# A change to a kernel

A Trainium2 kernel in raw Bass. Each change is traced through the code before it is run; then its result is given, and at the end why.

## The inputs

From the reference program:

~~~python
D_MODEL = 2048
BATCH = 1
SEQ = 256
DEPTH = 1
DEC_BATCH = 8
DEC_SEQ = 1
PAST_LEN = 2048
PAGE_SIZE = 128
N_META = 16
S5_WIDTH = D_MODEL // 2
S5_GROUP_CH = 16
S5_GROUPS = S5_WIDTH // S5_GROUP_CH
S5_STATE = 64
HG_WIDTH = D_MODEL - S5_WIDTH
HG_HEAD_DIM = 128
HG_HEADS = HG_WIDTH // HG_HEAD_DIM
HG_CHUNK = 64
IN_WIDTH = S5_WIDTH + 4 * HG_WIDTH
N_EXPERT_GROUPS = 4
EXPERTS_PER_GROUP = 8
N_EXPERTS = N_EXPERT_GROUPS * EXPERTS_PER_GROUP
EXPERT_TOP_K = 2
EXPERT_HIDDEN = D_MODEL // 4
EPS = 1e-6
kernel_name = "hymba_s5_hgrn2_hmoe_step"
~~~

The reference program's inputs, by name, type and shape:

~~~text
x_prompt: float32 [1, 256, 2048]
x_sample: float32 [8, 1, 2048]
state_s5_re: float32 [1, 8, 64, 64]
state_s5_im: float32 [1, 8, 64, 64]
state_hgrn: float32 [1, 8, 8, 128, 128]
meta_tokens: float32 [16, 2048]
norm_mix: float32 [1, 2048]
w_in: float32 [1, 2048, 5120]
s5_A_re: float32 [1, 64, 64]
s5_A_im: float32 [1, 64, 64]
s5_log_step: float32 [1, 64]
s5_B_re: float32 [1, 64, 64, 16]
s5_B_im: float32 [1, 64, 64, 16]
s5_C_re: float32 [1, 64, 16, 64]
s5_C_im: float32 [1, 64, 16, 64]
s5_D: float32 [1, 1024]
s5_w_glu: float32 [1, 1024, 1024]
s5_b_glu: float32 [1, 1024]
s5_out_gain: float32 [1, 1024]
hg_lb_logits: float32 [2, 1024]
hg_out_gain: float32 [1, 1024]
w_out: float32 [1, 2048, 2048]
norm_ffn: float32 [1, 2048]
w_coarse: float32 [1, 2048, 4]
b_coarse: float32 [1, 4]
w_fine: float32 [1, 2048, 32]
b_fine: float32 [1, 32]
w_gate: float32 [1, 32, 2048, 512]
w_up: float32 [1, 32, 2048, 512]
w_down: float32 [1, 32, 512, 2048]
norm_final: float32 [2048]
~~~

## The kernel

This version passes the check below. Parts that the changes do not touch are left out, as marked.

~~~python
import math
from contextlib import ExitStack
import concourse.bass as bass
from concourse import mybir
F32 = mybir.dt.float32
I32 = mybir.dt.int32
U32 = mybir.dt.uint32
U8 = mybir.dt.uint8
ALU = mybir.AluOpType
ACT = mybir.ActivationFunctionType
AX = mybir.AxisListType
P = 128
# ... lines 13 to 17 left out
BIG = 1024.0
# ... lines 19 to 30 left out
def hymba_step(nc, t):
    SEQ, D = t["x_prompt"].shape[1:]
    NS = t["x_sample"].shape[0]
    NM = t["meta_tokens"].shape[0]
# ... lines 35 to 40 stand in the diff
    N5 = W5 // P
    NJ = G5 * P5 // P
    HG = t["hg_out_gain"].shape[1]
    NH = HG // P
    NE, _, FH = t["w_gate"].shape[1:]
    NG = t["w_coarse"].shape[2]
    EG = NE // NG
    KF = FH // P
    CB = 256
    CAP = 64
# ... lines 51 to 54 left out
    with ctx:
        def sb(name, shape, dt=F32):
# ... lines 57 to 63 left out
        ident = sb("ident", [P, P])
        ones = sb("ones", [P, P])
        upper = sb("upper", [P, P])
        vecs = sb("vecs", [P, 80])
# ... lines 68 to 90 left out
        uT, gT = c(N5, T), c(NH, T)
        gT_at, x1_at = N5 * T, c.at
        qT, GT, kT = c(NH, T), c(NH, T), c(NH, T)
        xnT_at = c.at
        xnT = c(KD, T)
        tab_at = c.at
        turn_table = c(2, NJ, 33)
        rest_at = c.at
        c = Carver(arena, rest_at)
# ... lines 100 to 106 stand in the diff
        Braw, BP = [c(NJ, C5), c(NJ, C5)], [c(N5, P), c(N5, P)]
        Craw, CP = [c(N5, P5), c(N5, P5)], [c(N5, 2, P5), c(N5, 2, P5)]
# ... lines 109 to 127 left out
        vrow, h0row, r5 = c(P), c(2, 2, P), c(12, P)
        assert c.at <= x1_at
        xraw = Carver(arena, x1_at)(3, D)
# ... lines 131 to 133 left out
        BT, CT = [c(N5, P), c(N5, P)], [c(N5, P), c(N5, P)]
# ... lines 135 to 161 left out
        xgT = [c(KD, CAP), c(KD, CAP)]
        sg, up, hh = c(FH), c(FH), c(FH)
        hT = c(KF, CAP)
        lg, c8, e8, pick, f8 = c(3, NG + NE), c(3, 8), c(3, NG), c(3, NG, EG), c(3, EG)
        OH0, OH1, Mr = c(3, NE), c(3, NE), c(3, NE)
        assert c.at <= x1_at
# ... lines 168 to 174 stand in the diff
        bias36 = c(NG + NE)
        tid, valid, pgi, dv, w0, w1, grp, e0, e1 = (c(3) for _ in range(9))
        ohg = c(3, NG)
        iota32, slotid = c(NE), c(CAP)
# ... lines 179 to 186 left out
        idx_dst = [sb(f"idx_dst{i}", [CAP, 1], U32) for i in range(2)]
# ... lines 188 to 190 left out
        PB = [ctx.enter_context(nc.psum_tensor(f"bank{i}", [P, 512], F32)) for i in range(8)]
# ... lines 192 to 194 left out
        V_MIX, V_FFN, V_D, V_BGLU, V_G5, V_LB0, V_LB1, V_GH = 0, KD, 32, 40, 48, 56, 64, 72
        def sems(names):
            return [sem(n) for n in names.split()]
        x_loaded = [sem(f"x_loaded{i}") for i in range(3)]
        vec_loaded, s5_loaded, bc_loaded, wr_loaded = sems("vec_loaded s5_loaded bc_loaded wr_loaded")
        slot_loaded = [sem(f"slot_loaded{i}") for i in range(6)]
        pool_consts, dve_consts, act_step, dve_step, pool_step = sems("pool_consts dve_consts act_step dve_step pool_step")
        x_rms, xn_made, xt_done, xt_copied, vec_t, vec_copied = sems("x_rms xn_made xt_done xt_copied vec_t vec_copied")
        lb_in, lb_exp = sems("lb_in lb_exp")
        s5_exp_in, s5_exp, s5_sin_in, s5_sin, s5r_ready = sems("s5_exp_in s5_exp s5_sin_in s5_sin s5r_ready")
        par_t, par_copied, ang_ready, table_ready = sems("par_t par_copied ang_ready table_ready")
        mat_ready, mat_t, mat_copied = sems("mat_ready mat_t mat_copied")
        proj_done, proj_read, v_summed, g_done, g_read, silu_done = sems(
            "proj_done proj_read v_summed g_done g_read silu_done")
        bu_done, bu_read, turn_ready, turn_used = sems("bu_done bu_read turn_ready turn_used")
        h_ready, h_used, y_done, y5_ready, fin_copied = sems("h_ready h_used y_done y5_ready fin_copied")
        gelu_done, k_ready, lnf_done, G_ready = sems("gelu_done k_ready lnf_done G_ready")
        diff_ready, exp_ready, qk_ready, att_done, att_read = sems("diff_ready exp_ready qk_ready att_done att_read")
        kgt_done, kgt_copied, st_done, st_ready, o_done, o_copied = sems("kgt_done kgt_copied st_done st_ready o_done o_copied")
# ... lines 214 to 216 left out
        S0_decayed, v_stored, v_spread, S1_ready, os_done = sems("S0_decayed v_stored v_spread S1_ready os_done")
        os_copied, os_turned, samp_copied = sems("os_copied os_turned samp_copied")
        glu_done, glu_read, y5g_ready, sq_ready, ss_done, rt_ready, yT_ready = sems(
            "glu_done glu_read y5g_ready sq_ready ss_done rt_ready yT_ready")
        banks_clear, rstd_ready, spread_done, spread_read = sems("banks_clear rstd_ready spread_done spread_read")
        fin_t, fin_read, fin_stored = sems("fin_t fin_read fin_stored")
        x_again, out_done, x1_ready = sems("x_again out_done x1_ready")
        squares_ready, r_sum, r_rms, x1_stored, xt2_done, xt2_copied = sems(
# ... lines 225 to 232 stand in the diff
        moe_done, gfin_loaded, ysum_done, f_rms, out_ready, out_stored = sems(
            "moe_done gfin_loaded ysum_done f_rms out_ready out_stored")
        yrow_loaded = [sem(f"yrow_loaded{i}") for i in range(3)]
        ysum_pool, rstd_last, out_ready_pool = sems("ysum_pool rstd_last out_ready_pool")
        PART_AT = {"u": 0, "q": W5, "f": W5 + HG, "v": W5 + 2 * HG, "g": W5 + 3 * HG}
        NB = W5 // CB
        STEPS = [(part, m) for part in "ufqv" for m in range(NB)]
        NW, NO = len(STEPS), D // CB
# ... lines 241 to 250 left out
        for j in range(NJ):
            at = EIGHTHS * NB + j * EIGHTHS * (NW - NB) // NJ
            S5_TILES[divmod(at, EIGHTHS)] = j
# ... lines 254 to 259 stand in the diff
        CHUNKS = ((0, P), (P, P), (2 * P, LAST))
# ... lines 261 to 284 left out
        def _(sp):
            def load_gate_up(e, q):
                w = t["w_gate"] if q % 2 == 0 else t["w_up"]
                half = D // 2
                src = w[0][bass.ds(e, 1), (q // 2) * half:(q // 2 + 1) * half, :]
                sp.dma_start(slot(MOE_SLOT[q], KD // 2), src.rearrange("a (k p) n -> p (a k) n", p=P)) \
                    .then_inc(slot_loaded[MOE_SLOT[q]], 16)
            def load_down(e, s):
                half = FH // 2
                src = t["w_down"][0][bass.ds(e, 1), (s - 4) * half:(s - 3) * half, :]
                sp.dma_start(slot(s, KF // 2), src.rearrange("a (k p) n -> p (a k) n", p=P)) \
                    .then_inc(slot_loaded[s], 16)
            def pre_load(n):
# ... lines 298 to 305 left out
                if n < OUT_AT:
                    part, m = STEPS[n] if n < NW else HEAD_BLOCKS[n - NW][:2]
                    if part == "glu":
                        src = t["s5_w_glu"][0, :, m * 2 * CB:(m + 1) * 2 * CB]
                    else:
                        c0 = PART_AT[part] + m * CB
                        src = t["w_in"][0, :, c0:c0 + CB]
                else:
                    o = n - OUT_AT
# ... lines 315 to 323 stand in the diff
                if b >= 3:
                    sp.wait_ge(os_done, b - 2)
                    sp.wait_ge(S0_stored[b % 3], 16 * (b // 3))
                else:
                    sp.wait_ge(y5_ready, N5)
                    sp.wait_ge(v_summed, NB)
                sp.dma_start(S0[b % 3], t["state_hgrn"][0, b].rearrange("h k v -> k h v")).then_inc(S0_loaded[b % 3], 16)
            def spread_v(b):
                if b:
                    sp.wait_ge(S1_ready, b)
                sp.dma_start(vk, v_dram[b:b + 1, :].broadcast_to([P, HG])).then_inc(v_spread, 16)
            sp.wait_ge(v_summed, NB)
            sp.dma_start(v_dram, v_tok[LAST:TT[2], 2, :]).then_inc(v_stored, 16)
# ... lines 337 to 353 left out
            for tile in range(3):
                for at, rows in token_rows(tile):
                    sp.dma_start(x1[at:at + rows.shape[0], tile, :], rows).then_inc(x_again, 16)
# ... lines 357 to 377 left out
            for tile in range(3):
                sp.dma_start(x1_dram[tile * P:tile * P + TT[tile], :], x1[0:TT[tile], tile, :]).then_inc(x1_stored, 16)
            sp.wait_ge(logit_done, 1)
# ... lines 381 to 392 stand in the diff
                    sp.dma_start(y[0:P - NM, :], x1[NM:P, 0, :]).then_inc(out_stored, 16)
# ... lines 394 to 401 left out
            for b in range(2):
# ... lines 403 to 412 stand in the diff
            for z, name in enumerate(("state_s5_re", "state_s5_im")):
                src = t[name][0].rearrange("(h b) (j g) p -> h b j (g p)", g=2, h=2)
                for half in range(2):
                    act.dma_start(h0row[:, z, half, :], src[half].rearrange("b j n -> (b j) n")).then_inc(s5_loaded, 16)
            step = Chain(act, act_step)
            def token_rms(src, scratch, tile, signal):
                n = TT[tile]
                s = token_stats[0:n, tile:tile + 1]
                step.link(nc.scalar.activation(scratch[0:n, :], src[0:n, tile, :], ACT.Square, accum_out=s))
# ... lines 422 to 428 stand in the diff
                act.dma_start(Braw[z], t[bn][0].rearrange("(j g) p c -> (g p) j c", g=2)).then_inc(bc_loaded, 16)
                act.dma_start(Craw[z], t[cn][0].rearrange("(i g) c p -> (g c) i p", g=8)).then_inc(bc_loaded, 16)
            act.dma_start(bias36[:, 0:NG], t["b_coarse"].broadcast_to([P, NG])).then_inc(wr_loaded, 16)
            act.dma_start(bias36[:, NG:NG + NE], t["b_fine"].broadcast_to([P, NE])).then_inc(wr_loaded, 16)
# ... lines 433 to 441 left out
            def evac(n, b):
# ... lines 443 to 449 stand in the diff
                    ins = nc.scalar.activation(GT[:, i, :], bank[:, 0:T], ACT.Sigmoid)
                elif part == "q":
                    ins = nc.scalar.activation(qT[:, i, :], bank[:, 0:T], ACT.Copy, scale=float(P) ** -0.5)
                elif b == 0:
                    ins = nc.scalar.activation(v_tok[:, 0:2, m * CB:(m + 1) * CB],
                                               bank[:, 0:2 * CB].rearrange("p (a n) -> p a n", a=2), ACT.Copy)
# ... lines 456 to 460 left out
                ins.then_inc(proj_read, 1)
            def keep_last(j):
                act.wait_ge(h_ready, j + 1)
                nc.scalar.activation(fin[:, :, :, j], Hst[j % NHST][:, :, TP - 1:T], ACT.Copy).then_inc(fin_copied, 1)
            for n in range(NW):
# ... lines 466 to 469 left out
                if STEPS[n] == ("f", 0):
                    act.wait_ge(xt_done, 12)
# ... lines 472 to 482 left out
            act.wait_ge(y5_ready, N5)
            nc.scalar.activation(uT, uT, ACT.Gelu_apprx_tanh).then_inc(gelu_done, 1)
# ... lines 485 to 504 left out
            for h in range(NH):
                b = h % 2
                act.wait_ge(glu_done, h + 1)
                nc.scalar.activation(sgT[:, h, :], PB[2][:, 0:T], ACT.Sigmoid,
                                     bias=vecs[:, V_BGLU + h:V_BGLU + h + 1]).then_inc(glu_read, 1)
# ... lines 510 to 515 left out
                else:
                    act.wait_ge(g_read, NH)
                    nc.scalar.activation(gT, gT, ACT.Silu).then_inc(silu_done, 1)
                    for i in range(N5):
                        act.wait_ge(y5g_ready, i + 1)
                        nc.scalar.activation(sgT[:, i, :], uT[:, i, :], ACT.Square).then_inc(sq_ready, 1)
# ... lines 522 to 537 left out
            for z, (pn, sn) in enumerate((("s5_re_prompt", "s5_re_sample"), ("s5_im_prompt", "s5_im_sample"))):
                act.dma_start(t[pn][0, 0].rearrange("(j g) p -> j (g p)", g=2), fin_rows[0:NJ, z, 0, :]).then_inc(fin_stored, 16)
                rows = t[sn][0].rearrange("b (j g) p -> (b j) (g p)", g=2)
                act.dma_start(rows[0:2 * NJ], fin_rows[NJ:3 * NJ, z, 0, :]).then_inc(fin_stored, 16)
                act.dma_start(rows[2 * NJ:5 * NJ], fin_rows[0:3 * NJ, z, 1, :]).then_inc(fin_stored, 16)
                act.dma_start(rows[5 * NJ:8 * NJ], fin_rows[0:3 * NJ, z, 2, :]).then_inc(fin_stored, 16)
# ... lines 544 to 563 left out
            def round_act(R):
                with act.Fori(0, NE // 2) as i:
                    for b in range(2):
# ... lines 567 to 569 left out
                        nc.scalar.activation(sg[0:CAP, :], PB[b][0:CAP, :], ACT.Silu, scale=rcol[b][:, 0:1])
                        nc.scalar.activation(up[0:CAP, :], PB[b][CAP:P, :], ACT.Copy).then_inc(act_ready, 1)
                        act.wait_ge(down_done, x * 2 + 2)
                        act.wait_ge(rows_free, x + 1)
                        for cc in range(4):
                            ins = nc.scalar.activation(yout[b][0:CAP, cc * 512:(cc + 1) * 512],
# ... lines 576 to 582 stand in the diff
                s = token_stats[0:n, tile:tile + 1]
                step.link(nc.scalar.activation(ynorm[0:n, :], x1[0:n, tile, :], ACT.Square, accum_out=s))
                nc.scalar.activation(s, s, ACT.Sqrt, bias=eps_col[0:n, :], scale=1.0 / D).then_inc(f_rms, 1)
        @block.gpsimd
        def _(pool):
            def made(ins):
                ins.then_inc(pool_consts, 1)
            made(pool.memset(ident[:, :], 0.0))
# ... lines 591 to 623 left out
            for h in range(NH):
                b = h % 2
                if h == 1:
                    pool.wait_ge(h_ready, NJ)
# ... lines 628 to 640 left out
            pool.engine_nop().then_inc(rows_free, 1)
            pool.engine_nop().then_inc(rows_free, 1)
            pool.wait_ge(x1_stored, 48)
            last_token, last_row = pool.to_reg(T - 1), pool.to_reg(2 * T - 1)
            def gather(g, p):
                pool.wait_ge(idx_ready, g + 1)
# ... lines 647 to 650 left out
            def round_rows(R):
                if not is_first(R):
                    pool.wait_ge(tr_done, R * (NE + 1) + 1)
                gather(R * (NE + 1), 0)
                with pool.Fori(0, NE // 2) as i:
                    for b in range(2):
                        x = i * 2 + (R * NE + b)
                        g = i * 2 + (R * (NE + 1) + b + 1)
                        pool.wait_ge(tr_done, g)
# ... lines 660 to 666 left out
                        pool.sem_inc(rows_free, 1)
# ... lines 668 to 670 left out
            def add_rows(tile):
                n = TT[tile]
                pool.wait_ge(yrow_loaded[tile], 32)
                xt = x1[0:n, tile, cols]
                step.link(pool.tensor_tensor(xt, xt, yrow[2 * tile][0:n, cols], ALU.add))
                pool.tensor_tensor(xt, xt, yrow[2 * tile + 1][0:n, cols], ALU.add).then_inc(ysum_pool, 1)
            def norm_rows(i, tile):
                n = TT[tile]
                pool.wait_ge(rstd_last, i + 1)
                xt = x1[0:n, tile, cols]
                step.link(pool.tensor_tensor(xt, xt, gfin[0:n, cols], ALU.mult))
# ... lines 682 to 712 stand in the diff
                    ins = pe.matmul(bank[at:at + TT[2], 0:CB], lhs[k][:, 2 * P:T], w[:, k, :], start=(k < 4), stop=(k >= KD - 4),
                                    tile_position=(0, at))
                return ins
            def project(n, eighth_work):
                part, _ = STEPS[n]
                s = n % PRE_SLOTS
                w = slot(s, KD)
                pe.wait_ge(slot_loaded[s], 16 * (n // PRE_SLOTS + 1))
                if n == 0:
# ... lines 722 to 730 stand in the diff
                                if k % 4 == 0:
                                    eighth_work(tile * 4 + k // 4)
                                ins = pe.matmul(bank[:, tile * CB:(tile + 1) * CB], xnT[:, k, tile * P:(tile + 1) * P],
                                                w[:, k, :], start=(k == 0), stop=(k == KD - 1))
                    elif part == "v":
                        ins = last_tile(bank, [xnT[:, k] for k in range(KD)], w)
                    else:
                        for k in range(KD):
                            if k % 4 == 0:
                                eighth_work(b * 4 + k // 4)
# ... lines 741 to 766 stand in the diff
                    pe.wait_ge(s5r_ready, 1)
                    pe.wait_ge(vec_copied, 1)
                    for q, row in enumerate((3, 5, 8, 9, 6, 7)):
                        ins = pe.transpose(PB[7][:, P + q * NJ:P + (q + 1) * NJ], r5[0:NJ, row, :], ident[0:NJ, 0:NJ])
# ... lines 771 to 776 left out
                else:
                    pe.wait_ge(mat_ready, n)
                    pe.wait_ge(par_copied, 2)
                    for z in range(2):
                        for q in range(2):
                            bank = PB[4 + 2 * z + q]
                            if n == 2:
                                pe.wait_ge(mat_copied, 2 * z + q + 1)
                            for a in range(4):
                                i = 4 * q + a
                                src = BP[z][:, i, :] if n == 1 else CP[z][:, i].rearrange("p a b -> p (a b)")
                                ins = pe.transpose(bank[:, a * P:(a + 1) * P], src, ident[:, :])
                            ins.then_inc(mat_t, 1)
            for n in range(NW):
                def between(q):
                    if (n, q) in PARAMETERS_AT:
# ... lines 793 to 803 stand in the diff
                if ks[0] == 0:
# ... lines 805 to 807 left out
                for k in ks:
                    ins = pe.matmul(PB[2][:, 0:T], slot(s, KD)[:, k, (i % 2) * P:(i % 2 + 1) * P], xnT[:, k, :],
                                    start=(k == 0), stop=(k == KD - 1))
                if ks[-1] == KD - 1:
                    ins.then_inc(g_done, 1)
            def sum_y5(i):
                pe.wait_ge(sq_ready, i + 1)
                ins = pe.matmul(PB[2][:, 0:T], ones[:, :], sgT[:, i, :], start=(i == 0), stop=(i == N5 - 1))
                if i == N5 - 1:
                    ins.then_inc(ss_done, 1)
            def sum_head(h):
                pe.wait_ge(o_copied, h + 1)
                pe.wait_ge(kgt_copied, NH)
                ins = pe.matmul(PB[7][0:NH, 0:TP], one_of_eight[:, NH - 1 - h:2 * NH - 1 - h], qT[:, h, 0:TP],
# ... lines 822 to 830 stand in the diff
            pe.wait_ge(v_summed, NB)
            for h in range(NH):
                b = h % 2
                cols = slice(h * P, (h + 1) * P)
# ... lines 835 to 849 left out
                for l in range(8):
# ... lines 851 to 853 left out
                    bank = PB[4 + l % 2]
# ... lines 855 to 888 left out
                for half in range(2):
                    for a in range(4):
                        ins = pe.matmul(PB[half][32 * a:32 * a + NS, 0:P], q_own[:, 4 * half + a, h, :],
                                        S0[h % 3][:, 4 * half + a, :], start=(h == 0), stop=(h == NS - 1),
                                        tile_position=(0, 32 * a))
# ... lines 894 to 897 left out
            for hd in range(NH):
                half, a = hd // 4, hd % 4
                rows = slice(32 * a, 32 * a + NS)
# ... lines 901 to 908 left out
            pe.wait_ge(sq_ready, N5 + 1)
# ... lines 910 to 933 left out
            def logits_of(o):
                for kk in range(2):
# ... lines 936 to 939 left out
                    ins = pe.matmul(PB[6][64 * kk:64 * kk + NG + NE, 0:T], wr[:, k, :], xn2T[:, k, :], start=(k < 2), stop=(k >= KD - 2),
                                    tile_position=(0, 64 * kk))
                if o == NO - 1:
                    ins.then_inc(part_logits, 1)
            for o in range(NO):
# ... lines 945 to 947 left out
                for b in range(2):
                    unit = 2 * o + b
# ... lines 950 to 953 left out
                    if unit >= 4:
                        pe.wait_ge(x1_ready, unit - 3)
# ... lines 956 to 980 left out
            pe.nop().then_inc(tr_done, 1)
            def list_of(g, e):
                pe.wait_ge(oh_ready, g + 1)
# ... lines 984 to 986 left out
                ins.then_inc(list_done, 1)
            def turn_64(out, rows, waits):
                eye = ident[0:CAP, 0:CAP]
                return pe.matmul(out, rows, eye, start=True, stop=True) if waits else pe.transpose(out, rows, eye)
            def transpose_rows(p):
                for k in range(KD):
                    ins = turn_64(PB[4 + k // 8][:, (k % 8) * CAP:(k % 8 + 1) * CAP], xg[p][0:CAP, k * P:(k + 1) * P], k == 0)
                ins.then_inc(tr_done, 1)
            def round_pe(R):
# ... lines 996 to 1002 stand in the diff
                transpose_rows(0)
                with pe.Fori(0, NE // 2) as i:
# ... lines 1005 to 1011 stand in the diff
                            sg_, su_ = MOE_SLOT[2 * half], MOE_SLOT[2 * half + 1]
                            pe.wait_ge(slot_loaded[sg_], x * 16 + 16 * (FILLS[sg_] + 1))
                            pe.wait_ge(slot_loaded[su_], x * 16 + 16 * (FILLS[su_] + 1))
                            for k in range(KD // 2):
                                kk = half * (KD // 2) + k
                                for at, s in ((0, sg_), (CAP, su_)):
                                    ins = pe.matmul(PB[b][at:at + CAP, :], xgT[b][:, kk, :], slot(s, KD // 2)[:, k, :],
                                                    start=(kk == 0), stop=(kk == KD - 1))
# ... lines 1020 to 1043 left out
        def _(dve):
            step = Chain(dve, dve_step)
            TS, TTo, STT = nc.vector.tensor_scalar, nc.vector.tensor_tensor, nc.vector.scalar_tensor_tensor
            nc.vector.memset(ones[:, :], 1.0)
# ... lines 1048 to 1073 stand in the diff
            TTo(lb_tmp[:, 1, :], vecs[:, V_LB1:V_LB1 + 8], lb_tmp[:, 2, :], ALU.subtract).then_inc(lb_in, 1)
            R = [r5[0:NJ, q, :] for q in range(12)]
            two = [r.rearrange("p (a b) -> p a b", a=2) for r in R]
            stepc = R[2][:, 2:4].unsqueeze(2).broadcast_to([NJ, 2, P5])
# ... lines 1078 to 1089 left out
            TS(R[5], R[5], PI_BELOW, -PI_BELOW, ALU.min, ALU.max).then_inc(s5_sin_in, 1)
# ... lines 1091 to 1154 left out
            TS(ang_sin, ang_sin, 0.5, -0.5, ALU.min, ALU.max).then_inc(ang_ready, 1)
# ... lines 1156 to 1158 left out
            TS(ang_cos, ang_cos, 0.5, -0.5, ALU.min, ALU.max).then_inc(ang_ready, 1)
            fr, fi = (sc5[:, q, :].unsqueeze(2).broadcast_to([P, NJ, C5]) for q in (4, 5))
            for z in range(2):
# ... lines 1162 to 1165 left out
                for g in range(2):
                    rows = slice(64 * g, 64 * g + 64)
# ... lines 1168 to 1181 left out
            def make_k(h):
                dve.wait_ge(proj_read, 4 * NB)
                step.link(TS(GT[:, h, :], GT[:, h, :], one_minus_lb[:, h:h + 1], lb[:, h:h + 1], ALU.mult, ALU.add))
                step.add(nc.vector.tensor_copy(fs[:, h, :], GT[:, h, TP:T]))
                TS(kT[:, h, :], GT[:, h, :], -1.0, 1.0, ALU.mult, ALU.add).then_inc(k_ready, 1)
# ... lines 1187 to 1192 left out
            def add_v_parts(n):
                m = STEPS[n][1]
                dve.wait_ge(proj_read, 2 * n + 2)
                v = v_part[0:TT[2]]
                step.link(TTo(v[:, 0:2, :], v[:, 0:2, :], v[:, 2:4, :], ALU.add))
                TTo(v_tok[0:TT[2], 2, m * CB:(m + 1) * CB], v[:, 0, :], v[:, 1, :], ALU.add).then_inc(v_summed, 1)
# ... lines 1199 to 1210 stand in the diff
                step.add(TTo(M1[:, 0], re[:, 0:TP], cos, ALU.mult))
                step.add(TTo(M1[:, 1], im[:, 0:TP], cos, ALU.mult))
                step.add(TTo(M2[:, 0], im[:, 0:TP], sin, ALU.mult))
                step.add(TTo(M2[:, 1], re[:, 0:TP], sin, ALU.mult))
                step.add(TTo(hst[:, 0, TP:T], re[:, TP:T], Zs[:, 0, :, j], ALU.add))
                TTo(hst[:, 1, TP:T], im[:, TP:T], Zs[:, 1, :, j], ALU.add).then_inc(bu_read, 1)
# ... lines 1217 to 1219 left out
                for z in range(2):
                    step.add(nc.vector.tensor_tensor_scan(Gs[:, z], sc5[:, 0, j:j + 1].broadcast_to([P, TP]), Wt[:, z], 0.0,
# ... lines 1222 to 1226 left out
                step.add(TTo(M2[:, 1], Gs[:, 0], sin, ALU.mult))
                step.settle()
# ... lines 1229 to 1235 stand in the diff
                    make_k(j - F_TILE)
                if j >= G_TILE:
# ... lines 1238 to 1241 left out
            add_v_parts(NW - 1)
            dve.wait_ge(proj_read, 2 * NW)
# ... lines 1244 to 1246 left out
            dve.wait_ge(y5_ready, N5)
# ... lines 1248 to 1258 left out
            for h in range(NH):
# ... lines 1260 to 1273 left out
                for l in range(8):
# ... lines 1275 to 1278 left out
                    bank = PB[4 + l % 2]
# ... lines 1280 to 1286 left out
                    if h == NH - 1:
                        dve.wait_ge(glu_read, NH)
                        TTo(uT[:, l, :], uT[:, l, :], sgT[:, l, :], ALU.mult).then_inc(y5g_ready, 1)
# ... lines 1290 to 1334 left out
            def copy_block(o):
                for kk in range(2):
                    k = 2 * o + kk
                    dve.wait_ge(xt2_done, k + 1)
                    TS(xn2T[:, k, :], PB[4 + kk][:, 0:T], vecs[:, V_FFN + k:V_FFN + k + 1], None, ALU.mult).then_inc(xt2_copied, 1)
            for o in range(NO):
                for b in range(2):
                    unit = 2 * o + b
                    if b == 1 and o >= 1:
                        copy_block(o - 1)
                    dve.wait_ge(out_done, unit + 1)
# ... lines 1346 to 1379 left out
            TTo(e8, lg[:, :, 0:NG], gmax[:, :, 0:1].broadcast_to([P, 3, NG]), ALU.subtract).then_inc(sm_in, 1)
# ... lines 1381 to 1440 left out
            def places(e):
                TTo(oh[:, :, :], rankm[:, :, bass.ds(e, 1)].broadcast_to([P, 3, CAP]),
                    slotid.unsqueeze(1).broadcast_to([P, 3, CAP]), ALU.is_equal).then_inc(oh_ready, 1)
# ... lines 1444 to 1452 stand in the diff
                    ins = TTo(xgT[p][:, 8 * q:8 * q + 8, :], PB[4 + q][:, :].rearrange("p (a n) -> p a n", a=8),
                              vecs[:, V_FFN + 8 * q:V_FFN + 8 * q + 8].unsqueeze(2).broadcast_to([P, 8, CAP]), ALU.mult)
                ins.then_inc(xgT_ready, 1)
            def round_dve(R):
                g0 = R * (NE + 1)
                if not is_first(R):
                    dve.wait_ge(list_done, g0)
                    TS(rankm, rankm, -float(CAP), None, ALU.add).then_inc(lists_ready, 1)
                    dve.wait_ge(lists_ready, R + 1)
# ... lines 1462 to 1467 stand in the diff
                        x = i * 2 + (R * NE + b)
# ... lines 1469 to 1480 stand in the diff
            dve.wait_ge(gfin_loaded, 16)
            cols = slice(0, V_COLS)
            def add_rows(tile):
                n = TT[tile]
                dve.wait_ge(yrow_loaded[tile], 32)
                xt = x1[0:n, tile, cols]
                step.link(TTo(xt, xt, yrow[2 * tile][0:n, cols], ALU.add))
                TTo(xt, xt, yrow[2 * tile + 1][0:n, cols], ALU.add).then_inc(ysum_done, 1)
            def norm_rows(i, tile):
                n = TT[tile]
                dve.wait_ge(f_rms, i + 1)
                r = token_stats[0:n, 3 + tile:4 + tile]
                nc.vector.reciprocal(r, token_stats[0:n, tile:tile + 1]).then_inc(rstd_last, 1)
# ... lines 1494 to 1505 stand in the diff
        'w_fine', 'b_fine', 'w_gate', 'w_up', 'w_down', 'norm_final']
# ... lines 1507 to 1524 left out
    for name, shape in zip(_OUTS, shapes):
# ... lines 1526 to 1529 left out
~~~

## The check

Each version is built for the chip and then run in the instruction-level simulator with its race detector on. The run must end, and the outputs must be finite and agree with the reference within bounds. A version can fail by a data race, a semaphore race, a deadlock, NaN or inf, wrong values, a read of memory that it has not written, or a refusal by the build. The simulator fills memory that was never written with NaN and refuses most reads of bytes that still belong to an earlier tile.

## Change 1, to the kernel above

~~~diff
--- before.py
+++ after.py
@@ -35,6 +35,7 @@
     TP = NM + SEQ
     T = TP + NS
     TT = [P, P, T - 2 * P]
+    TILE_ORDER = (2, 0, 1)
     KD = D // P
     G5, P5, C5 = t["s5_B_re"].shape[1:]
     W5 = G5 * C5
@@ -100,7 +101,7 @@
         turn = [c(2, TP), c(2, TP)]
         turn_tmp = [c(2, TP), c(2, TP)]
         M1, M2, Wt, Gs = c(2, TP), c(2, TP), c(2, TP), c(2, TP)
-        NHST = 3
+        NHST = 5
         Hst = [c(2, T) for _ in range(NHST)]
         assert c.at <= rest_at + 7168
         c = Carver(arena, rest_at)
@@ -168,7 +169,6 @@
         yrow = [ring[:, i // 2, (i % 2) * D:(i % 2 + 1) * D] for i in range(6)]
         gfin = Carver(arena, xnT_at + 3 * CAP)(D)
         ynorm = Carver(arena, tab_at)(D)
-        LAST_ORDER = (2, 0, 1)
         V_COLS = D - 640
         route = sb("route", [P, 707])
         c = Carver(route, 0)
@@ -225,8 +225,8 @@
             "squares_ready r_sum r_rms x1_stored xt2_done xt2_copied")
         part_logits, logitsT_ready, logit_done, sm_in, sm_exp, route_ready, rank_done, lists_ready = sems(
             "part_logits logitsT_ready logit_done sm_in sm_exp route_ready rank_done lists_ready")
-        oh_ready, list_done, idx_ready, tr_done, xgT_ready, wait_carried = sems(
-            "oh_ready list_done idx_ready tr_done xgT_ready wait_carried")
+        oh_ready, list_done, idx_ready, dst_ready, tr_done, xgT_ready, wait_carried = sems(
+            "oh_ready list_done idx_ready dst_ready tr_done xgT_ready wait_carried")
         gathered, scattered = ([sem(f"{n}{i}") for i in range(2)] for n in ("gathered", "scattered"))
         gate_up_done, act_ready, h_made, hT_done, hT_ready, down_done, rows_ready, rows_free = sems(
             "gate_up_done act_ready h_made hT_done hT_ready down_done rows_ready rows_free")
@@ -254,6 +254,8 @@
         STEP_OF = {j: n for (n, _), j in S5_TILES.items()}
         assert len(S5_TILES) == NJ
         PARAMETERS_AT = [(NB - 2, 0), (NB - 1, 0), (NB - 1, 4)]
+        PROJ_BANKS = 3
+        BU_BANKS = ((4, 5), (7, 3))
         def half_tiles(n, b):
             per_half = EIGHTHS if STEPS[n][0] == "v" else EIGHTHS // 2
             return [S5_TILES[n, q] for q in range(b * per_half, min((b + 1) * per_half, EIGHTHS)) if (n, q) in S5_TILES]
@@ -315,9 +317,16 @@
                     src = t["w_out"][0, :, o * CB:(o + 1) * CB]
                 sp.dma_start(slot(n % PRE_SLOTS, src.shape[0] // P), src.rearrange("(k p) n -> p k n", p=P)) \
                     .then_inc(slot_loaded[n % PRE_SLOTS], 16)
-            for tile in range(3):
+            def load_vectors():
+                for name, at in (("norm_mix", V_MIX), ("norm_ffn", V_FFN), ("s5_D", V_D), ("s5_b_glu", V_BGLU),
+                                 ("s5_out_gain", V_G5), ("hg_lb_logits", V_LB0), ("hg_out_gain", V_GH)):
+                    rows = t[name].rearrange("a (k p) -> (a k) p", p=P)
+                    sp.dma_start(vrow[at:at + rows.shape[0], :], rows).then_inc(vec_loaded, 16)
+            for tile in TILE_ORDER:
                 for at, rows in token_rows(tile):
                     sp.dma_start(xraw[at:at + rows.shape[0], tile, :], rows).then_inc(x_loaded[tile], 16)
+                if tile == TILE_ORDER[0]:
+                    load_vectors()
             for n in range(NW + PRE_SLOTS):
                 pre_load(n)
             def load_S0(b):
@@ -381,12 +390,12 @@
             sp.dma_start(gfin, t["norm_final"].rearrange("(a n) -> a n", a=1).broadcast_to([P, D])).then_inc(gfin_loaded, 16)
             run_rounds(sp, round_loads)
             sp.wait_ge(moe_done, 1)
-            for tile in LAST_ORDER:
+            for tile in TILE_ORDER:
                 for j in range(2):
                     r0 = j * T + tile * P
                     sp.dma_start(yrow[2 * tile + j][0:TT[tile], :], y_dram[r0:r0 + TT[tile], :]).then_inc(yrow_loaded[tile], 16)
             y = t["y_prompt"][0]
-            for i, tile in enumerate(LAST_ORDER):
+            for i, tile in enumerate(TILE_ORDER):
                 sp.wait_ge(out_ready, i + 1)
                 sp.wait_ge(out_ready_pool, i + 1)
                 if tile == 0:
@@ -403,10 +412,6 @@
                 sp.wait_ge(st_stored[b], 16 * NH // 2)
         @block.scalar
         def _(act):
-            for name, at in (("norm_mix", V_MIX), ("norm_ffn", V_FFN), ("s5_D", V_D), ("s5_b_glu", V_BGLU),
-                             ("s5_out_gain", V_G5), ("hg_lb_logits", V_LB0), ("hg_out_gain", V_GH)):
-                rows = t[name].rearrange("a (k p) -> (a k) p", p=P)
-                act.dma_start(vrow[at:at + rows.shape[0], :], rows).then_inc(vec_loaded, 16)
             act.dma_start(r5[0:NJ, 0, :], t["s5_A_re"].rearrange("a (j g) p -> (a j) (g p)", g=2)).then_inc(s5_loaded, 16)
             act.dma_start(r5[0:NJ, 1, :], t["s5_A_im"].rearrange("a (j g) p -> (a j) (g p)", g=2)).then_inc(s5_loaded, 16)
             act.dma_start(r5[0:NJ, 2, 0:2], t["s5_log_step"].rearrange("a (j g) -> (a j) g", g=2)).then_inc(s5_loaded, 16)
@@ -422,7 +427,7 @@
                 nc.scalar.activation(s, s, ACT.Sqrt, bias=eps_col[0:n, :], scale=1.0 / D).then_inc(signal, 1)
             act.wait_ge(dve_consts, 1)
             nc.scalar.activation(token_stats[:, 7:8], eps_col[:, :], ACT.Sqrt)
-            for tile in range(3):
+            for tile in TILE_ORDER:
                 act.wait_ge(x_loaded[tile], 16 * len(token_rows(tile)))
                 token_rms(xraw, xsq, tile, x_rms)
             for z, (bn, cn) in enumerate((("s5_B_re", "s5_C_re"), ("s5_B_im", "s5_C_im"))):
@@ -443,7 +448,7 @@
                 part, m = STEPS[n]
                 unit = 2 * n + b
                 act.wait_ge(proj_done, unit + 1)
-                bank, i = PB[unit % 4], 2 * m + b
+                bank, i = PB[unit % PROJ_BANKS], 2 * m + b
                 if part == "u":
                     ins = nc.scalar.activation(uT[:, i, :], bank[:, 0:T], ACT.Copy)
                 elif part == "f":
@@ -576,7 +581,7 @@
                                                        PB[2 + cc // 2][(cc % 2) * CAP:(cc % 2 + 1) * CAP, :], ACT.Copy)
                         ins.then_inc(rows_ready, 1)
             run_rounds(act, round_act)
-            for i, tile in enumerate(LAST_ORDER):
+            for i, tile in enumerate(TILE_ORDER):
                 n = TT[tile]
                 act.wait_ge(ysum_done, i + 1)
                 act.wait_ge(ysum_pool, i + 1)
@@ -682,31 +687,28 @@
                 pool.tensor_tensor(xt, xt, token_stats[0:n, 3 + tile:4 + tile].broadcast_to([n, D - V_COLS]), ALU.mult) \
                     .then_inc(out_ready_pool, 1)
             pool.wait_ge(gfin_loaded, 16)
-            add_rows(LAST_ORDER[0])
-            add_rows(LAST_ORDER[1])
-            norm_rows(0, LAST_ORDER[0])
-            add_rows(LAST_ORDER[2])
-            norm_rows(1, LAST_ORDER[1])
-            norm_rows(2, LAST_ORDER[2])
+            add_rows(TILE_ORDER[0])
+            add_rows(TILE_ORDER[1])
+            norm_rows(0, TILE_ORDER[0])
+            add_rows(TILE_ORDER[2])
+            norm_rows(1, TILE_ORDER[1])
+            norm_rows(2, TILE_ORDER[2])
         @block.tensor
         def _(pe):
             pe.wait_ge(pool_consts, 4)
             pe.wait_ge(vec_loaded, 16 * 7)
             pe.transpose(PB[7][:, 0:80], vrow[0:80, :], ident[0:80, 0:80]).then_inc(vec_t, 1)
-            def transpose_tokens(src, ready, done, copied):
-                for tile in range(3):
-                    n = TT[tile]
-                    pe.wait_ge(ready, tile + 1)
-                    for q in range(KD // 4):
-                        unit = tile * (KD // 4) + q
-                        if unit >= 4:
-                            pe.wait_ge(copied, unit - 3)
-                        for a in range(4):
-                            k = 4 * q + a
-                            ins = pe.transpose(PB[unit % 4][:, a * P:a * P + n], src[0:n, tile, k * P:(k + 1) * P],
-                                               ident[0:n, 0:n])
-                        ins.then_inc(done, 1)
-            transpose_tokens(xraw, xn_made, xt_done, xt_copied)
+            for i, tile in enumerate(TILE_ORDER):
+                n = TT[tile]
+                pe.wait_ge(xn_made, i + 1)
+                for q in range(KD // 4):
+                    unit = i * (KD // 4) + q
+                    if unit >= 4:
+                        pe.wait_ge(xt_copied, unit - 3)
+                    for a in range(4):
+                        k = 4 * q + a
+                        ins = pe.transpose(PB[unit % 4][:, a * P:a * P + n], xraw[0:n, tile, k * P:(k + 1) * P], ident[0:n, 0:n])
+                    ins.then_inc(xt_done, 1)
             def last_tile(bank, lhs, w):
                 for k in range(KD):
                     at = 32 * (k % 4)
@@ -722,9 +724,9 @@
                     pe.wait_ge(xt_copied, 12)
                 for b in range(2):
                     unit = 2 * n + b
-                    if unit >= 4:
-                        pe.wait_ge(proj_read, unit - 3)
-                    bank = PB[unit % 4]
+                    if unit >= PROJ_BANKS:
+                        pe.wait_ge(proj_read, unit - PROJ_BANKS + 1)
+                    bank = PB[unit % PROJ_BANKS]
                     if part == "v" and b == 0:
                         for tile in range(2):
                             for k in range(KD):
@@ -741,26 +743,28 @@
                             ins = pe.matmul(bank[:, 0:T], w[:, k, b * P:(b + 1) * P], xnT[:, k, :],
                                             start=(k == 0), stop=(k == KD - 1))
                     ins.then_inc(proj_done, 1)
-            def bu(j):
-                i, a = j // 4, j % 4
-                rows = slice(32 * a, 32 * a + 32)
+            def bu_pair(j):
+                i = j // 4
                 if j % 4 == 0:
                     pe.wait_ge(proj_read, i + 1)
-                if j >= 1:
+                if j >= 2:
                     pe.wait_ge(bu_read, j)
                 else:
                     pe.wait_ge(mat_copied, 8)
                 for z in range(2):
-                    ins = pe.matmul(PB[4 + z][:, 0:T], BT[z][rows, i, :], uT[rows, i, :], start=True, stop=True)
-                ins.then_inc(bu_done, 1)
-            def y_of(j):
-                i, a = j // 4, j % 4
-                pe.wait_ge(h_ready, j + 1)
-                if a == 0 and i >= 1:
+                    for jj in (j, j + 1):
+                        rows = slice(32 * (jj % 4), 32 * (jj % 4) + 32)
+                        ins = pe.matmul(PB[BU_BANKS[jj % 2][z]][:, 0:T], BT[z][rows, i, :], uT[rows, i, :], start=True, stop=True)
+                        if z == 1:
+                            ins.then_inc(bu_done, 1)
+            def y_of(i):
+                pe.wait_ge(h_ready, 4 * i + 4)
+                if i >= 1:
                     pe.wait_ge(y5_ready, i)
                 for z in range(2):
-                    ins = pe.matmul(PB[6][32 * a:32 * a + 32, 0:T], CT[z][:, i, 32 * a:32 * a + 32], Hst[j % NHST][:, z, :],
-                                    start=(z == 0), stop=(z == 1))
+                    for a in range(4):
+                        ins = pe.matmul(PB[6][32 * a:32 * a + 32, 0:T], CT[z][:, i, 32 * a:32 * a + 32], Hst[(4 * i + a) % NHST][:, z, :],
+                                        start=(z == 0), stop=(z == 1), tile_position=(0, 32 * a))
                 ins.then_inc(h_used, 1)
             def parameters(n):
                 if n == 0:
@@ -793,11 +797,11 @@
                         parameters(PARAMETERS_AT.index((n, q)))
                     if (n, q) in S5_TILES:
                         j = S5_TILES[n, q]
-                        bu(j)
-                        if j >= 2:
-                            y_of(j - 2)
+                        if j % 2 == 0:
+                            bu_pair(j)
+                        if j % 4 == 1 and j > 1:
+                            y_of(j // 4 - 1)
                 project(n, between)
-            y_of(NJ - 2)
             def project_g(i, ks):
                 n = G_BLOCK[i // 2]
                 s = n % PRE_SLOTS
@@ -822,9 +826,9 @@
                                 start=(h == 0), stop=(h == NH - 1))
                 if h == NH - 1:
                     ins.then_inc(ss_done, 1)
-            pe.wait_ge(proj_read, 2 * NW - 1)
+            pe.wait_ge(proj_read, 2 * NW - 2)
             project_g(0, range(4))
-            y_of(NJ - 1)
+            y_of(N5 - 1)
             project_g(0, range(4, KD))
             pe.wait_ge(proj_read, 2 * NW)
             pe.wait_ge(y5_ready, N5)
@@ -996,7 +1000,7 @@
                 if is_first(R):
                     pe.wait_ge(lists_ready, 1)
                 else:
-                    pe.wait_ge(idx_ready, R * (NE + 1))
+                    pe.wait_ge(dst_ready, R * (NE + 1))
                     pe.wait_ge(xgT_ready, R * (NE + 1))
                 list_of(R * (NE + 1), 0)
                 pe.wait_ge(gathered[0], R * (16 * 17) + 16)
@@ -1005,7 +1009,7 @@
                     for b in range(2):
                         x = i * 2 + (R * NE + b)
                         g = i * 2 + (R * (NE + 1) + b + 1)
-                        pe.wait_ge(idx_ready, g)
+                        pe.wait_ge(dst_ready, g)
                         list_of(g, i * 2 + (b + 1))
                         pe.wait_ge(xgT_ready, g)
                         for half in range(2):
@@ -1048,26 +1052,24 @@
             nc.vector.memset(one_of_eight[:, :], 0.0)
             nc.vector.memset(square_sums[:, :, :], 0.0)
             nc.vector.memset(eps_col[:, :], EPS).then_inc(dve_consts, 1)
-            for tile in range(3):
+            for i, tile in enumerate(TILE_ORDER):
                 n = TT[tile]
-                dve.wait_ge(x_rms, tile + 1)
+                dve.wait_ge(x_rms, i + 1)
                 r = token_stats[0:n, 3 + tile:4 + tile]
                 step.link(nc.vector.reciprocal(r, token_stats[0:n, tile:tile + 1]))
                 TS(xraw[0:n, tile, :], xraw[0:n, tile, :], r, None, ALU.mult).then_inc(xn_made, 1)
             dve.wait_ge(vec_t, 1)
             nc.vector.tensor_copy(vecs[:, :], PB[7][:, 0:80]).then_inc(vec_copied, 1)
             dve.wait_ge(vec_copied, 1)
-            def copy_transposed(dst, gain, done, copied):
-                for tile in range(3):
-                    n = TT[tile]
-                    for q in range(KD // 4):
-                        unit = tile * (KD // 4) + q
-                        dve.wait_ge(done, unit + 1)
-                        TTo(dst[:, 4 * q:4 * q + 4, tile * P:tile * P + n],
-                            PB[unit % 4][:, :].rearrange("p (a n) -> p a n", a=4)[:, :, 0:n],
-                            vecs[:, gain + 4 * q:gain + 4 * q + 4].unsqueeze(2).broadcast_to([P, 4, n]), ALU.mult) \
-                            .then_inc(copied, 1)
-            copy_transposed(xnT, V_MIX, xt_done, xt_copied)
+            for i, tile in enumerate(TILE_ORDER):
+                n = TT[tile]
+                for q in range(KD // 4):
+                    unit = i * (KD // 4) + q
+                    dve.wait_ge(xt_done, unit + 1)
+                    TTo(xnT[:, 4 * q:4 * q + 4, tile * P:tile * P + n],
+                        PB[unit % 4][:, :].rearrange("p (a n) -> p a n", a=4)[:, :, 0:n],
+                        vecs[:, V_MIX + 4 * q:V_MIX + 4 * q + 4].unsqueeze(2).broadcast_to([P, 4, n]), ALU.mult) \
+                        .then_inc(xt_copied, 1)
             nc.vector.memset(one_of_eight[:, NH - 1:NH], 1.0)
             step.link(TTo(lb_tmp[:, 2, :], vecs[:, V_LB0:V_LB0 + 8], vecs[:, V_LB1:V_LB1 + 8], ALU.max))
             TTo(lb_tmp[:, 0, :], vecs[:, V_LB0:V_LB0 + 8], lb_tmp[:, 2, :], ALU.subtract)
@@ -1199,12 +1201,12 @@
             for j in range(NJ):
                 b = j % 2
                 hst = Hst[j % NHST]
-                re, im = PB[4], PB[5]
+                re, im = (PB[q] for q in BU_BANKS[b])
                 cos, sin = turn[b][:, 0], turn[b][:, 1]
                 dve.wait_ge(bu_done, j + 1)
                 dve.wait_ge(turn_ready, j + 1)
                 if j >= NHST:
-                    dve.wait_ge(h_used, j - NHST + 1)
+                    dve.wait_ge(h_used, (j - NHST) // 4 + 1)
                     dve.wait_ge(fin_copied, j - NHST + 1)
                 if j >= 1:
                     dve.wait_ge(h_ready, j)
@@ -1229,7 +1231,7 @@
                 TTo(hst[:, 0, 0:TP], M1[:, 0], M2[:, 0], ALU.subtract).then_inc(turn_used, 1)
                 TTo(hst[:, 1, 0:TP], M1[:, 1], M2[:, 1], ALU.add).then_inc(h_ready, 1)
                 for i in ((j - 5) // 4,) if j % 4 == 1 and j > 1 else (N5 - 1,) if j == NJ - 1 else ():
-                    dve.wait_ge(h_used, 4 * i + 4)
+                    dve.wait_ge(h_used, i + 1)
                     STT(uT[:, i, :], uT[:, i, :], vecs[:, V_D + i:V_D + i + 1], PB[6][:, 0:T], ALU.mult, ALU.add) \
                         .then_inc(y5_ready, 1)
                 if F_TILE <= j < F_TILE + NH:
@@ -1444,9 +1446,10 @@
             def indices(g, p):
                 dve.wait_ge(list_done, g + 1)
                 TS(idx_tok[p][:, :], PB[7][0:CAP, 0:1], BIG, None, ALU.add)
-                TS(idx_dst[p][:, :], PB[7][0:CAP, 1:2], BIG, None, ALU.add)
                 nc.vector.tensor_copy(rcol[p][:, :], PB[7][0:CAP, 3:4])
                 nc.vector.tensor_copy(gcol[p][:, :], PB[7][0:CAP, 2:3]).then_inc(idx_ready, 1)
+            def destinations(p):
+                TS(idx_dst[p][:, :], PB[7][0:CAP, 1:2], BIG, None, ALU.add).then_inc(dst_ready, 1)
             def rows_in(g, p):
                 dve.wait_ge(tr_done, g + 2)
                 for q in range(2):
@@ -1462,6 +1465,7 @@
                     dve.wait_ge(rows_free, R * NE + 2)
                 places(0)
                 indices(g0, 0)
+                destinations(0)
                 rows_in(g0, 0)
                 with dve.Fori(0, NE // 2) as i:
                     for b in range(2):
@@ -1469,12 +1473,13 @@
                         g = i * 2 + (R * (NE + 1) + b + 1)
                         dve.wait_ge(list_done, g)
                         places(i * 2 + (b + 1))
-                        dve.wait_ge(rows_free, x + 2)
                         indices(g, 1 - b)
                         dve.wait_ge(act_ready, x + 1)
                         STT(hh[0:CAP, :], sg[0:CAP, :], gcol[b][:, 0:1], up[0:CAP, :], ALU.mult, ALU.mult).then_inc(h_made, 1)
                         dve.wait_ge(hT_done, x + 1)
                         nc.vector.tensor_copy(hT, PB[6][:, 0:KF * CAP].rearrange("p (a n) -> p a n", a=KF)).then_inc(hT_ready, 1)
+                        dve.wait_ge(rows_free, x + 2)
+                        destinations(1 - b)
                         rows_in(g, 1 - b)
             run_rounds(dve, round_dve)
             dve.wait_ge(moe_done, 1)
@@ -1494,12 +1499,12 @@
                 dve.wait_ge(rstd_last, i + 1)
                 xt = x1[0:n, tile, cols]
                 STT(xt, xt, r, gfin[0:n, cols], ALU.mult, ALU.mult).then_inc(out_ready, 1)
-            add_rows(LAST_ORDER[0])
-            add_rows(LAST_ORDER[1])
-            norm_rows(0, LAST_ORDER[0])
-            add_rows(LAST_ORDER[2])
-            norm_rows(1, LAST_ORDER[1])
-            norm_rows(2, LAST_ORDER[2])
+            add_rows(TILE_ORDER[0])
+            add_rows(TILE_ORDER[1])
+            norm_rows(0, TILE_ORDER[0])
+            add_rows(TILE_ORDER[2])
+            norm_rows(1, TILE_ORDER[1])
+            norm_rows(2, TILE_ORDER[2])
 _INS = ['x_prompt', 'x_sample', 'state_s5_re', 'state_s5_im', 'state_hgrn', 'meta_tokens', 'norm_mix', 'w_in',
         's5_A_re', 's5_A_im', 's5_log_step', 's5_B_re', 's5_B_im', 's5_C_re', 's5_C_im', 's5_D', 's5_w_glu',
         's5_b_glu', 's5_out_gain', 'hg_lb_logits', 'hg_out_gain', 'w_out', 'norm_ffn', 'w_coarse', 'b_coarse',
~~~

### Trace

1. Hunks in order.
- `TILE_ORDER = (2, 0, 1)` is new and replaces `LAST_ORDER`.
- `NHST` goes 3 to 5, so two more `Hst` tiles of [2, 280].
- A `dst_ready` semaphore is added.
- `PROJ_BANKS = 3` and `BU_BANKS = ((4, 5), (7, 3))` are new.
- SP loads tiles 2, 0, 1 and takes over the seven `vrow` DMAs from ACT.
- The final loops on SP, ACT, pool and DVE take the new name.
- ACT norms follow `TILE_ORDER`, and `evac` uses `unit % 3`.
- PE token transposes are inlined in the new order.
- `project` waits for three banks.
- `bu_pair` and a four-tile `y_of(i)` replace the per-tile forms; their schedule and the tail waits change.
- PE list waits move from `idx_ready` to `dst_ready`.
- DVE front loops are reordered, scan banks and `h_used` counts change, and `idx_dst` is split into `destinations`.

2. Sizes: T=280, TP=272, NJ=32, N5=8, NB=4, NW=16. The `rest_at` carve is `turn` 1088, `turn_tmp` 1088, `M1..Gs` 4×544=2176 and `Hst` 5×560=2800, in total 7152 words. The assert allows 7168, so the build accepts it. Slots 3 and 4 cover words 6032 to 7152. The overlay at the same start holds Braw 1024, BP 2048, Craw 1024, CP 2048, ending at 6144; what follows is in lines left out. The old assert already placed everything below 7168 at the disposal of the scan buffers. The overlay's visible readers finish before the scan: PE reads BP and CP before `mat_copied` 8, and `bu_pair(0)` waits for that.

3. Front order. ACT increments `x_rms` for tiles 2, 0, 1 in turn; DVE waits `x_rms, i + 1` and uses column `tile` on both sides. `xn_made` counts the same way. PE units 0-3 are tile 2 with n=24: output [128, 24], input [24, 128], `ident[0:24, 0:24]`. DVE reads `[:, :, 0:n]`, only the written columns. Unit 4 waits `xt_copied` 1, unit 11 waits 8. `project(0)` waits `xt_copied` 12. Counts agree.

4. Does moving `vrow` lose an ordering? PE waits `vec_loaded, 16 * 7` before its transpose, and seven DMAs still give 112. `load_vectors` is called once, after tile 2. No wait stood in front of the old DMAs on ACT, so none was dropped.

5. Projection banks. Units 0-2 take banks 0-2 with no wait; unit 3 waits `proj_read` 1, so unit 0 has been read. Unit 31 (bank 1) waits 29, meaning unit 28 has been read, and 28 % 3 = 1. `evac` uses the same modulus. `project_g(0)` writes PB[2], whose last user is unit 29; `proj_read` of `2 * NW - 2` = 30 covers it.

6. Are banks 3 and 7 free for odd tiles? Bank 3 held token transposes, closed by `xt_copied` 12. Bank 7 held the vector transpose (`vec_copied`), `r5` transposes (`par_copied` 2) and matrix transposes, and `bu_pair(0)` waits `mat_copied` 8. After the scan, the head code follows `pe.wait_ge(y5_ready, N5)`, which DVE signals only after tile 31 has been read. Both banks close.

7. `bu_pair`. For j=0 the matmuls go to banks 4, 7, 5, 3. Adjacent ones use different row groups, and the Trainium skill's PSUM page warns that row tiles must not write one bank at once; the four banks differ. `bu_done` rises on bank 5, then bank 3. Matmuls complete in program order by the TensorE page, so `bu_done` 1 implies banks 4 and 5, and 2 implies all. Pair 2 waits `bu_read` 2 and pair 30 waits 30: both earlier tiles were read. `uT[rows, i]` is covered by `proj_read, i + 1` at j%4==0; the j%4==2 pair follows on the same queue.

8. `y_of(i)`. The start flags now run z outermost across four column tiles in PB[6]. Does one start clear another's partial sum? Clearing is per bank and 32-partition quadrant, and each `a` owns one quadrant, so z=1 accumulates correctly. `tile_position=(0, 32 * a)` matches output partition 32a and operands from partition 0.

9. `Hst` reuse. Tile 5 overwrites slot 0 and waits `h_used` 1 (group 0 read) and `fin_copied` 1. Tile 8 overwrites tile 3, waiting 1; tile 9 overwrites tile 4, group 1, waiting 2. Tile 31 overwrites tile 26, group 6, waiting 7. Each matches the group of the displaced tile.

10. Could the coarser `y_of` hang? At j=5 PE has already issued `bu_pair(4)`; `y_of(0)` waits `h_ready` 4, and tiles 0-4 need no `h_used`. Tile 5 then needs `h_used` 1, issued before `bu_pair(6)`, which waits `bu_read` 6. In the middle, tile 17 needs `h_used` 4, from `y_of(3)` at j=17; that waits `h_ready` 16 and `y5_ready` 3, given after tile 13. At the end `y_of(6)` is at j=29, tiles 30 and 31 need 7, and `y_of(7)` after the loop waits `h_ready` 32 and `y5_ready` 7. DVE's last wait is `h_used` 8. Every tile j depends only on PE positions up to j. The placement of `keep_last` and `add_v_parts` is in lines left out; a copy of tile j at or just after its own position, before its slot is needed again, adds no cycle, even with three banks.

11. `uT[:, i, :]` is rewritten after `h_used, i + 1`; all eight `bu` matmuls that read it precede `y_of(i)` on PE. PB[6] is rewritten only after `y5_ready, i`. Closed.

12. MoE counts. `dst_ready` gets one in the prelude and 32 in the loop, 33 per round, matching `R * (NE + 1)`. PE at trip x of round 0 waits `dst_ready` x+1: the PB[7] reads for list x are over, since `destinations` follows `indices` on DVE, a strict FIFO by the PSUM page. List x+1 may then overwrite PB[7].

13. `indices` now runs before the `rows_free` wait. What does it overwrite? `idx_tok[1-b]` was used by gather x-1; DVE's `rows_in` for x-1 waited for that transpose, which PE issues after `gathered`. `rcol[1-b]` was read by the Silu of x-1, and DVE waited `act_ready` x in trip x-1. `gcol[1-b]` was read by the `hh` product of x-1, and DVE waited `hT_done` x behind it in trip x-1. `idx_dst[1-b]`, read by scatter x-1, is written after `rows_free` x+2, which is two initial credits plus x scatters. Next-round preludes keep `rows_free, R * NE + 2`.

14. Does scatter x see its `idx_dst`? The pool's lines are left out, but its rows come from `rows_ready`, after `down_done`; the down product uses `hT`, copied by DVE in trip x, after `destinations` for x in trip x-1 or the prelude. That chain orders it.

15. Does the late `rows_free` wait form a cycle? It needs scatter x-1, hence the ACT output of x-1, all upstream of trip x. `idx_ready` x+2 is raised earlier than before, so the gather is freer. PE list x+2 waits `dst_ready` x+2, needed only by trip x+1. No cycle shows.

16. No fault was found. The riskiest new accesses are the paired writes into banks 3 and 7, closed by `pe.wait_ge(bu_read, j)` and `mat_copied` 8, and the early `rcol` write, closed by `dve.wait_ge(act_ready, x + 1)` of the previous trip. The remaining risk lies in unseen lines: a leftover `h_used` count or the overlay above word 6144. The forecast is a pass.

Verdict before the run: it passes the check (chance of passing: 82 in 100).

### Result

The version failed with a semaphore race.

~~~text
SemaphoreRace: Pool (I-1424) increments semaphore 233:rows_free from 2 to 3 and is not ordered after DVE (I-6276)'s wait for it >= 2, which can be met by Pool (I-1392) (incremented it to 2) and also by this update: on hardware the wait may pass after either.
~~~

## Trying a fix

Pool's I-1392 raises `rows_free` to 2, the second initial credit; Pool's I-1424 raises it to 3, likely after scatter 0. DVE's I-6276 is trip 0's `dve.wait_ge(rows_free, x + 2)`. Before the change it preceded `idx_ready`, `h_made` and `hT_ready`, so scatter x followed it. The change put it behind the `hT` copy. `hT_ready` now lets the down product, ACT's `rows_ready` and likely scatter x proceed before DVE waits, and nothing orders increment 3 after the two credits either. A repair can put the wait before something scatter x needs, or order increment 3 after the two credits. In front of the `hT` copy is the latest such printed place, and keeps `indices` early. The other moved waits, on `dst_ready`, `bu_read`, `h_used`, `h_ready`, `y5_ready` and `proj_read`, have increments ordered after the wait or the counted increments.

~~~diff
--- before.py
+++ after.py
@@ -1478,6 +1478,6 @@
                         STT(hh[0:CAP, :], sg[0:CAP, :], gcol[b][:, 0:1], up[0:CAP, :], ALU.mult, ALU.mult).then_inc(h_made, 1)
                         dve.wait_ge(hT_done, x + 1)
+                        dve.wait_ge(rows_free, x + 2)
                         nc.vector.tensor_copy(hT, PB[6][:, 0:KF * CAP].rearrange("p (a n) -> p a n", a=KF)).then_inc(hT_ready, 1)
-                        dve.wait_ge(rows_free, x + 2)
                         destinations(1 - b)
                         rows_in(g, 1 - b)
~~~

Scatter x now follows `hT_ready` x+1 and so the wait for x+2, which also orders the increment to 3 after both credits for ACT's later waits. No cycle appears: the wait needs scatter x-1, whose rows ACT copied before `act_ready` x+1. `idx_dst` is still written after the wait, and no count or space changes. The remaining risk is a second fault hidden behind this one, or an unseen pool line ordering the increment differently. Chance of passing: 87 in 100.

The patched version passed the check.

The pass confirms that `rows_free` raises no race with the wait ahead of the `hT` copy; the patched version was not run on a chip. The patch restores the order that the checker asks for and keeps `indices` and `destinations` split. It gives up the overlap of that copy with scatter x-1. The place of scatter x before the increment rests on left-out pool lines, as the try's "likely" says. No other printed place needs mending.

## Why change 1 failed

The rule, from the message and the detector's reading of a wait for at least a count: an increment that the wait did not count, and that can also meet it in place of one that it counted, must be ordered after the wait, or after the increments that it counted. Before the change the wait stood ahead of `indices`, so everything that trip x hands to the scatter was issued behind it.

On a chip the named pair looks harmless (not run): the count only rises, 3 also satisfies the wait, and `idx_dst[1]` has no earlier scatter to protect in trip 0. The checker alone objects.

The trace in hindsight. Steps 13 and 15 stopped short. Step 13 closed `idx_dst` with "two initial credits plus x scatters", which is the right lower bound but says nothing about the next increment. Step 15 tested the late wait only for a cycle and ended "No cycle shows". Neither asked whether scatter x's increment to x+3 could arrive before DVE passed its wait for x+2.

Step 14 already held the answer: it traced scatter x back to the `hT` copy of trip x. In the diff, `.then_inc(hT_ready, 1)` stands before the moved `dve.wait_ge(rows_free, x + 2)`, so that chain no longer starts behind the wait. The patched version starts it there again.

The false step is 16. Its "No fault was found" and its forecast of a pass were wrong, and it put the remaining risk in unseen lines although the moved wait is printed in the diff. It named banks 3 and 7 and the `rcol` write as riskiest; the moved wait belonged first.

To carry over. When a wait on a counting semaphore is moved later on its engine, check that the increment after the awaited one still depends on something issued behind that wait, or on the increments that the wait counts. Absence of a cycle and a sufficient count do not show this.
